# A change to a kernel

A Trainium2 kernel in Tile. Each change is traced through the code before it is run; then its result is given, and at the end why.

## The inputs

From the reference program:

~~~python
D_MODEL = 1024
BATCH = 1
SEQ = 512
DEPTH = 2
N_HEADS = 16
HEAD_DIM = D_MODEL // N_HEADS
D_FF = -(-8 * D_MODEL // (3 * 256)) * 256
N_A_LAYERS = DEPTH // 2
N_B_LAYERS = DEPTH - N_A_LAYERS
BLOCK = 128
ROPE_THETA = 10000.0
NORM_EPS = 1e-6
DILATED_BRANCHES = ((128, 1), (512, 4), (2048, 16))
N_A_LAYERS_2 = DEPTH // 2
N_B_LAYERS_2 = DEPTH - N_A_LAYERS_2
HG_HEADS = 8
HG_DIM = D_MODEL // HG_HEADS
HG_CHUNK = 32
SW_Q_HEADS = 16
SW_KV_HEADS = 4
SW_HEAD_DIM = D_MODEL // SW_Q_HEADS
SW_GROUP = SW_Q_HEADS // SW_KV_HEADS
SW_WINDOW = 128
REL_BUCKETS = 32
REL_MAX_DIST = 128
FFN_DIM = 2816
CONV_WIDTH = 3
ALPHA = (2.0 * DEPTH) ** 0.25
BETA = (8.0 * DEPTH) ** -0.25
LN_EPS = 1e-5
RMS_EPS = 1e-6
_drawn_inputs = setup_inputs
def setup_inputs(seed=0):
    out = dict(first_inputs(seed))
    for name, value in second_inputs(seed + 1).items():
        if name != "x":
            out[name + "_2"] = value
    return out
def setup_inputs(seed=0):
    import zlib
    import numpy as np
    out = dict(_drawn_inputs(seed))
    spreads = {}
    factors = {'norm_mix': 3.402,
     'norm_kv': 8.0,
     'norm_ffn': 3.038,
     'norm_final': 2.821,
     'hgrn_lb_logits_2': 4.947,
     'hgrn_gnorm_w_2': 29.438,
     'swa_sinks_2': 31.274,
     'rel_bias_2': 4.545,
     'ffn_conv_b_2': 8.0}
    for name, (base, spread) in spreads.items():
        noise = np.random.default_rng([zlib.crc32(name.encode()), seed]).standard_normal(out[name].shape)
        drawn = base * np.exp(spread * noise) if base else spread * noise
        out[name] = __import__('jax').numpy.asarray(drawn.astype(out[name].dtype))
    for name, factor in factors.items():
        out[name] = (out[name] * factor).astype(out[name].dtype)
    return out
~~~

## The kernel

This version passes the check below. Parts that the changes do not touch are left out, as marked.

~~~python
import math
from itertools import chain
import numpy as np
import concourse.bass as bass
from concourse import mybir
F32 = mybir.dt.float32
F32R = mybir.dt.float32r
I32 = mybir.dt.int32
U8 = mybir.dt.uint8
AF = mybir.ActivationFunctionType
ALU = mybir.AluOpType
PSUM = bass.MemoryType.PSUM
P = 128
S = 512
KT = 8
FT = 22
CHUNKS = ((0, 8), (8, 7), (15, 7))
ALPHA = 4.0 ** 0.25
LATE = 4
# ... lines 20 to 25 stand in the diff
def plan():
    out = []
    def cols(w, m, ks=range(KT), gain=None):
        out.append((w, [(k, m) for k in ks], gain))
    def rows(w, c, gain=None):
        for k0 in (0, 4):
            out.append((w, [(k, cc) for k in range(k0, k0 + 4) for cc in (c, c + 1)], gain))
    def late_out(w):
        for m in range(8):
            cols(w, m, range(LATE))
        for m0 in range(0, 8, LATE_M):
            out.append((w, [(k, m) for m in range(m0, m0 + LATE_M) for k in range(LATE, KT)], None))
    def gated(wa, ca, wb, cb, wd):
        for f0, nf in CHUNKS:
            for f in range(f0, f0 + nf):
                cols(wa, ca + f)
                cols(wb, cb + f)
            for m in range(8):
                cols(wd, m, range(f0, f0 + nf))
    for s in range(4):
        for c in (0, 1):
            cols("qkv", 2 * s + c)
        for c in (0, 1):
            cols("qkv", 8 + 2 * s + c)
        rows("qkv", 16 + 2 * s)
    late_out("o_a")
    gated("gate0", 0, "up0", 0, "down0")
# ... lines 53 to 59 stand in the diff
    gated("gate1", 0, "up1", 0, "down1")
    for g in range(5):
        if g:
            rows("hg_in", 14 + 2 * g)
            for c in (0, 1):
                cols("hg_in", 22 + 2 * g + c)
        if g < 4:
            for part in (0, 8):
                for c in (0, 1):
                    cols("hg_in", part + 2 * g + c)
    late_out("hg_out")
    gated("fi0", 0, "fi0", FT, "fo0")
    cols("skv", 0)
    rows("skv", 2)
    cols("skv", 1)
    for m in range(8):
        cols("swq", m)
# ... lines 77 to 134 left out
def _lay_out(x, norm_mix, w_qkv_a, w_o_a, norm_kv, w_kv, w_q_b, w_o_b, norm_ffn, w_gate, w_up, w_down,
# ... lines 136 to 138 left out
    mats = {
        "qkv": w_qkv_a[0], "o_a": w_o_a[0], "kv": w_kv, "q_b": w_q_b[0], "o_b": w_o_b[0],
# ... lines 141 to 148 left out
    for i, (name, tiles, _) in enumerate(blocks):
        m = mats[name]
        for t, (k, c) in enumerate(tiles):
            w[i, :, t * P:(t + 1) * P] = m[k * P:(k + 1) * P, c * P:(c + 1) * P]
    rows = {
# ... lines 154 to 157 left out
    for l in (0, 1):
        rows[f"ln_mix_g{l}"], rows[f"ln_mix_b{l}"] = ln_mix_g_2[l], ln_mix_b_2[l]
        rows[f"ln_ffn_g{l}"], rows[f"ln_ffn_b{l}"] = ln_ffn_g_2[l], ln_ffn_b_2[l]
        rows[f"cb{l}"] = ffn_conv_b_2[l]
        for t in range(3):
            rows[f"cw{l}{t}"] = ffn_conv_w_2[l, t]
    v = np.zeros((P, NVEC), np.float32)
    for n, (o, wd) in VOFF.items():
        v[:, o:o + wd] = rows[n].reshape(wd, P).T
    return {
        "xT": np.ascontiguousarray(x[0].T.reshape(KT, P, S).transpose(1, 0, 2)),
# ... lines 169 to 174 left out
    def next(self):
        self.i += 1
        return self.items[self.i % len(self.items)]
class Prog:
    def __init__(self, tc, A, out, stop=None):
        self.tc, self.nc, self.A, self.out, self.stop = tc, tc.nc, A, out, stop
    def defer(self, f):
        self.pend.append(f)
    def flush(self):
        pend, self.pend = self.pend, []
        for f in pend:
            f()
    def mm(self, out, l, r, start, stop=False):
        self.nc.tensor.matmul(out, lhsT=l, rhs=r, start=start, stop=True, skip_group_check=True)
    def warm(self, n):
        for _ in range(n):
            self.mm(self.bank[0][:, 0:P], self.ones, self.ones, True)
# ... lines 192 to 197 left out
    def w_dma(self, i):
        if i >= len(self.blocks):
            return
        nc, (name, tiles, gain) = self.nc, self.blocks[i]
        n = len(tiles) * P
        st = self.ring.tile([P, 1024], F32, name="wst", bufs=2)
        nc.sync.dma_start(out=st[:, 0:n], in_=self.A["w"][i, :, 0:n])
        if gain:
            k0 = tiles[0][0]
            nk = len(set(k for k, _ in tiles))
            g = self.vec(gain)[:, k0:k0 + nk]
            v = st[:, 0:n].rearrange("p (k c) -> p k c", k=nk)
            nc.gpsimd.tensor_tensor(out=v, in0=v, in1=g.unsqueeze(2).to_broadcast([P, nk, n // nk]), op=ALU.mult)
        self.staged[i] = st
    def w_room(self, pool, n):
        self.rooms.append((pool.tile([P, 1024], F32R, name=f"whi{n}", bufs=1), pool.tile([P, 1024], F32R, name=f"wlo{n}", bufs=1)))
    def w_hi(self):
# ... lines 215 to 218 left out
        while self.n_dma <= i:
# ... lines 220 to 222 left out
        self.split[i] = self.rooms.pop(0)
        self.nc.scalar.activation(out=self.split[i][0][:, 0:n], in_=self.staged[i][:, 0:n], func=AF.Copy)
    def w_lo(self, eng=None):
# ... lines 226 to 230 left out
        st, (hi, lo) = self.staged.pop(i), self.split[i]
        (eng or self.nc.vector).tensor_tensor(out=lo[:, 0:n], in0=st[:, 0:n], in1=hi[:, 0:n].bitcast(F32), op=ALU.subtract)
        while self.n_dma <= i + 2:
# ... lines 234 to 238 left out
        assert self.blocks[i][0] == name and i < self.n_lo, (i, self.blocks[i][0], name)
        return self.split[i]
    def w_free(self, n=1):
        for _ in range(n):
            self.rooms.append(self.split.pop(min(self.split)))
    def w_done(self, n, evac):
        self.w_free(n)
        for _ in range(n):
            self.w_hi()
        evac()
        for _ in range(n):
            self.w_lo()
    def mm3(self, out, lh, ll, rh, rl, start):
# ... lines 252 to 258 stand in the diff
            self.mm3(bank, hi[:, c], lo[:, c], rhs[0][:, k, :], rhs[1][:, k, :], t == 0)
# ... lines 260 to 266 stand in the diff
        for t, k in enumerate(ks):
            c = slice(t * P, (t + 1) * P)
            for (hi, lo), bank in zip(wa, banks):
                self.mm3(bank, hi[:, c], lo[:, c], rhs[0][:, k, :], rhs[1][:, k, :], t == 0)
            if mid and k == 6:
                mid()
        self.w_done(len(names), lambda: [evac(bank) for bank, evac in zip(banks, evacs)])
        yield
    def first_cols(self, names, rhs, banks, evacs, scaled=None, late=False):
        none = lambda bank: None
        yield from self.cols_n(names[:2], range(KT), rhs, banks[:2], (none, none))
        third = self.cols(names[2], range(KT), rhs, banks[2], none)
# ... lines 279 to 281 left out
        yield from third
# ... lines 283 to 285 left out
        for bank, evac in zip(banks, evacs):
            evac(bank)
        self.flush()
    def rows(self, name, lhs, banks, evac, grain=16):
        wb = [self.w_next(name), self.w_next(name)]
        for i in range(4):
            if i % 2 == 0:
                bank = banks.next()
            out = bank[:, 256 * (i % 2):256 * (i % 2) + 256]
            ts = slice(i * P, (i + 1) * P)
            for k in range(KT):
                hi, lo = wb[k // 4]
                c = slice((k % 4) * 256, (k % 4 + 1) * 256)
                xh, xl = lhs[0][:, k, ts], lhs[1][:, k, ts]
                self.mm(out, xh, hi[:, c], k == 0 and i % 2 == 0)
                self.mm(out, xl, hi[:, c], False)
                self.mm(out, xh, lo[:, c], False)
                if (k + 1) % grain == 0 and (i % 2 == 0 or k + 1 < KT):
                    yield
            if i % 2:
                ev = lambda: (evac(i - 1, bank[:, 0:256]), evac(i, bank[:, 256:512]))
                if i == 3:
                    self.w_done(2, ev)
                else:
                    ev()
                yield
    def half_unit(self, blk, rhs, bank, own=False):
        hi, lo = blk
        def f(k, cs):
            c = slice(k * P, (k + 1) * P)
# ... lines 316 to 318 left out
    def late_a(self, name, rhs, banks, evac, grain=4):
        for m in range(8):
            yield from self.cols(name, range(LATE), rhs, banks.next(), lambda b, m=m: evac(m, b), grain)
    def late_b(self, name, rhs, banks, evac, n=8 // LATE_M):
        for m0 in range(0, n * LATE_M, LATE_M):
            blk = self.w_next(name)
            for j in range(LATE_M):
                bank = banks.next()
                u = self.late_unit(blk, j, rhs, bank)
                for k in range(KT - LATE):
                    u(k, slice(0, S))
                if j == LATE_M - 1:
                    self.w_done(1, lambda: evac(m0 + j, bank))
                else:
                    evac(m0 + j, bank)
            yield
        self.flush()
    def late_ln(self, name, rhs, banks):
        def evac(m, bank):
            self.add_alpha(m, bank)
            self.ln_shift(m, banks)
        yield from self.late_a(name, rhs, banks, evac, 2 if name == "swo" else 4)
    def late_end(self, name, rhs, g, b):
        run(self.late_b(name, rhs, Ring(self.bank[0:6]), self.ln_add, 1))
        blks = [self.w_next(name) for _ in range(3)]
        units = [(LATE_M + LATE_M * i + j, KT - LATE, lambda bank, i=i, j=j: self.late_unit(blks[i], j, rhs, bank))
# ... lines 345 to 347 left out
    def late_unit(self, blk, j, rhs, bank):
        hi, lo = blk
        def f(k, cs):
            t = (KT - LATE) * j + k
            c = slice(t * P, (t + 1) * P)
            self.mm3(bank[:, 0:cs.stop - cs.start], hi[:, c], lo[:, c], rhs[0][:, LATE + k, cs], rhs[1][:, LATE + k, cs], k == 0)
        return f
    def weave(self, lin, n_lin, side, n_side, lead=0):
        done = 0
        for _ in range(lead):
            next(lin, None)
        for j in range(n_lin):
            next(lin, None)
            while done < n_side * (j + 1) // n_lin:
                next(side, None)
# ... lines 363 to 371 stand in the diff
        for h in (0, 1):
            own, oth = slice(64 * h, 64 * h + 64), slice(64 - 64 * h, 128 - 64 * h)
            nc.scalar.activation(out=t["sk"][h][own], in_=src[own], func=AF.Copy)
            self.defer(lambda h=h, own=own, oth=oth: nc.vector.tensor_tensor(
                out=t["sk"][h][oth], in0=src[own], in1=t["sk"][h][own].bitcast(F32), op=ALU.subtract))
    def pair_q(self, t, src):
        nc = self.nc
        for h in (0, 1):
            own, oth = slice(64 * h, 64 * h + 64), slice(64 - 64 * h, 128 - 64 * h)
            nc.scalar.activation(out=t["sq"][h][own], in_=src[own], func=AF.Copy)
            nc.vector.tensor_copy(out=t["sq"][h][oth], in_=src[own])
            self.defer(lambda h=h, own=own: nc.vector.tensor_tensor(
                out=t["ql"][own], in0=src[own], in1=t["sq"][h][own].bitcast(F32), op=ALU.subtract))
    def scores(self, out, t, h, lhs, ks, qs, start):
        own = slice(64 * h, 64 * h + 64)
        a = (t["sk"][h][:, ks], t["sq"][h][:, qs]), (t["sk"][h][own, ks], t["ql"][own, qs])
        for i, (k, q) in enumerate(a):
            self.mm(out, *((k, q) if lhs == "k" else (q, k)), start and i == 0)
    def split_act(self, dst, j, src, gain=None):
        nc = self.nc
        hi, lo = dst[0][:, j, :], dst[1][:, j, :]
        if gain is None:
            nc.scalar.activation(out=hi, in_=src, func=AF.Copy)
            self.defer(lambda: nc.vector.tensor_tensor(out=lo, in0=src, in1=hi.bitcast(F32), op=ALU.subtract))
        else:
            nc.scalar.activation(out=hi, in_=src, func=AF.Copy, scale=gain)
            self.defer(lambda: nc.vector.scalar_tensor_tensor(out=lo, in0=src, scalar=gain, in1=hi.bitcast(F32),
                                                              op0=ALU.mult, op1=ALU.subtract))
    def square_sum(self, m, src, eng):
# ... lines 401 to 403 left out
        else:
            sq = self.tmp.tile([P, S], F32, name="sq", bufs=3)
            nc.scalar.activation(out=sq, in_=src, func=AF.Square)
            self.defer(lambda: eng.tensor_tensor(out=self.acc, in0=self.acc, in1=sq, op=ALU.add))
    def rms_prep(self, m, gain):
        self.split_act(self.xn, m, self.x[:, m, :], self.vec(gain, m) if gain else None)
        self.square_sum(m, self.x[:, m, :], self.nc.gpsimd)
    def rsqrt(self, y, v, t):
# ... lines 412 to 414 left out
        yield
        for _ in range(3):
            ve.tensor_tensor(out=t, in0=y, in1=y, op=ALU.mult)
            yield
            ve.scalar_tensor_tensor(out=t, in0=t, scalar=-0.5, in1=v, op0=ALU.mult, op1=ALU.mult)
            yield
            ve.scalar_tensor_tensor(out=y, in0=t, scalar=1.5, in1=y, op0=ALU.add, op1=ALU.mult)
            yield
    def rms_stats(self):
        nc, bk, sm = self.nc, self.bank[7], self.small
        for i in range(4):
            self.mm(bk[:, 2 * i:2 * i + 2], self.acc[:, i * P:(i + 1) * P], self.ones[:, 0:2], i == 0)
        nc.vector.tensor_scalar(out=sm[:, 0:4], in0=bk[:, 0:8:2], scalar1=1.0 / 1024, scalar2=1e-6,
                                op0=ALU.mult, op1=ALU.add)
        run(self.rsqrt(self.r_tok, sm[:, 0:4], sm[:, 4:8]))
# ... lines 430 to 432 left out
    def rms_bcast(self):
        bk = self.bank[7]
        for i in range(4):
            self.mm(bk[:, i * P:(i + 1) * P], self.ones, self.dg[:, i, :], i == 0)
        self.nc.scalar.activation(out=self.r_bc, in_=bk, func=AF.Copy)
    def ln_shift(self, m, banks):
        nc = self.nc
        if m == 1:
            bk = banks.next()
            self.mm(bk, self.mean_w, self.x[:, 0, :], True)
            nc.scalar.activation(out=self.r_bc, in_=bk, func=AF.Copy)
        for j in {0: (), 1: (0, 1)}.get(m, (m,)):
            nc.gpsimd.tensor_tensor(out=self.x[:, j, :], in0=self.x[:, j, :], in1=self.r_bc, op=ALU.subtract)
    def ln_add(self, m, bank, cs=slice(0, S), direct=False):
        nc, x, n = self.nc, self.x[:, m, cs], cs.stop - cs.start
        nc.vector.tensor_tensor(out=x, in0=x, in1=bank[:, 0:n], op=ALU.add)
        self.flush()
        if direct:
            sq = self.tmp.tile([P, S], F32, name="sq", bufs=3)[:, 0:n]
            nc.scalar.activation(out=sq, in_=x, func=AF.Square)
            self.direct = (x, sq)
# ... lines 454 to 458 left out
        else:
            nc.gpsimd.tensor_tensor(out=acc1, in0=acc1, in1=x, op=ALU.add)
            sq = self.tmp.tile([P, S], F32, name="sq", bufs=3)[:, 0:n]
            nc.scalar.activation(out=sq, in_=x, func=AF.Square)
            self.defer(lambda: nc.vector.tensor_tensor(out=acc, in0=acc, in1=sq, op=ALU.add))
    def ln_stats(self, hf):
        nc, ve, bk = self.nc, self.nc.vector, self.bank[7]
        for i in (0, 1):
            ts, td = slice((2 * hf + i) * P, (2 * hf + i + 1) * P), slice(i * P, (i + 1) * P)
            for c, acc in ((0, self.acc1), (2, self.acc)):
                self.mm(bk[:, 4 * i + c:4 * i + c + 2], acc[:, ts], self.avg, i + c == 0)
                if self.direct:
                    self.mm(bk[:, 4 * i + c:4 * i + c + 2], self.direct[c // 2][:, td], self.avg, False)
# ... lines 472 to 475 left out
        yield
        ve.tensor_tensor(out=t, in0=m_, in1=m_, op=ALU.mult)
        yield
        ve.scalar_tensor_tensor(out=v, in0=ms, scalar=1e-5, in1=t, op0=ALU.add, op1=ALU.subtract)
        yield
        yield from self.rsqrt(r, v, t)
# ... lines 482 to 484 left out
        yield
        for i in (0, 1):
            ve.tensor_scalar(out=self.dg2[:, 2 * hf + i, :], in0=self.ident, scalar1=m_[:, i:i + 1], scalar2=None, op0=ALU.mult)
        yield
    def ln_bcast(self, hf):
        bk = self.bank[6 + hf]
        for a, d in ((0, self.dg), (256, self.dg2)):
            for i in (0, 1):
                self.mm(bk[:, a + i * P:a + (i + 1) * P], self.ones, d[:, 2 * hf + i, :], a + i == 0)
        cs = slice(256 * hf, 256 * hf + 256)
        self.nc.scalar.activation(out=self.acc[:, cs], in_=bk[:, 0:256], func=AF.Copy)
        self.nc.scalar.activation(out=self.r_bc[:, cs], in_=bk[:, 256:512], func=AF.Copy)
    def ln_apply(self, hf):
        nc, (g, b, split) = self.nc, self.ln_args
        cs = slice(256 * hf, 256 * hf + 256)
        ts = {}
        def scale(m):
# ... lines 502 to 560 left out
    def bridge(self, units, third, done, fill=()):
# ... lines 562 to 567 left out
        st = self.ln_stats(1)
# ... lines 569 to 580 left out
        for ks, us in ((range(1, 4), units[:2]), (range(4), units[2:]), (range(4, KT), units)):
            for k in ks:
# ... lines 583 to 593 left out
        run(rest)
        for k in range(KT):
# ... lines 596 to 600 left out
        for evac in done:
            self.w_hi()
            self.w_lo()
            evac()
    def ln_tail(self):
        rest, st = self.ln_rest, self.ln_stats(1)
        self.warm(6)
        for _ in range(3):
            next(rest)
        next(st)
        self.warm(14)
        for j, _ in enumerate(st):
# ... lines 613 to 615 left out
        run(rest)
        run(self.ln_apply(1))
    def add_res(self, m, bank):
        self.nc.vector.tensor_tensor(out=self.x[:, m, :], in0=self.x[:, m, :], in1=bank, op=ALU.add)
        self.flush()
    def add_alpha(self, m, bank):
        self.nc.vector.scalar_tensor_tensor(out=self.x[:, m, :], in0=self.x[:, m, :], scalar=ALPHA, in1=bank,
                                            op0=ALU.mult, op1=ALU.add)
        self.flush()
    def setup(self):
# ... lines 626 to 633 left out
        self.bank = [self.ps.tile([P, S], F32, name=f"bank{i}") for i in range(8)]
        self.vecs = f.tile([P, NVEC], F32, name="vecs")
        self.ident = f.tile([P, P], F32, name="ident")
        self.x = f.tile([P, KT, S], F32, name="x")
        self.xn = (f.tile([P, KT, S], F32R, name="xh"), f.tile([P, KT, S], F32R, name="xl"))
        nc.scalar.dma_start(out=self.vecs, in_=A["vecs"])
        nc.scalar.preload_act_table_set("natural_log_exp_and_others")
        for k in range(KT):
# ... lines 642 to 686 left out
    def rel_rows(self, heads):
        nc = self.nc
        for h in heads:
            bk = self.bank[3 + h % 2]
            self.mm(bk[:, 0:384], self.rel[:, h:h + 1].to_broadcast([33, P]), self.hot, True)
            r = self.tmp.tile([P, S], F32, name="sq", bufs=3)[:, 0:384]
            nc.scalar.activation(out=r, in_=bk[:, 0:384], func=AF.Copy)
            nc.sync.dma_start(out=self.A["rel_scratch"][h], in_=r)
    def stick(self):
        nc = self.nc
        lin, zr = Ring(self.bank[0:2] + self.bank[7:]), Ring(self.bank[2:6])
        with self.tc.tile_pool(name="stick", bufs=1) as pool:
            o = (pool.tile([P, KT, S], F32R, name="oh"), pool.tile([P, KT, S], F32R, name="ol"))
            identr, ntri = pool.tile([P, P], F32R, name="identr"), pool.tile([P, P], F32R, name="ntri")
            nones, causal = pool.tile([P, P], F32R, name="nones"), pool.tile([P, P], F32R, name="causal")
            consts = []
            for t, n in ((ntri, "ntri"), (causal, "causal")):
                e = pool.tile([P, S], F32, name="e", bufs=2)
                self.load_const(e[:, 0:P], n)
                consts.append((t, e[:, 0:P]))
            qk, vs = {}, {}
            def ev_q(s, c):
# ... lines 709 to 715 stand in the diff
                def f(bank):
                    t = self.tmp.tile([P, S], F32, name="sq", bufs=3)
                    nc.vector.tensor_tensor(out=t, in0=bank, in1=self.r_bc, op=ALU.mult)
                    self.pair_k(qk[2 * s + c], t)
                return f
            def ev_v(s):
                def f(i, bank):
                    nc.scalar.activation(out=vs[s][:, i, :], in_=bank, func=AF.Copy,
                                         scale=self.r_tok[:, i:i + 1])
                return f
            def group(s):
                vs[s] = pool.tile([P, 4, 256], F32, name="v", bufs=2)
                ev = [ev_q(s, 0), ev_q(s, 1), ev_k(s, 0), ev_k(s, 1)]
                if s == 0:
                    yield from self.first_cols(("qkv",) * 3, self.xn, self.bank[2:5], ev[:3], late=True)
                    nc.vector.tensor_copy(out=identr, in_=self.ident)
                    nc.vector.tensor_scalar(out=nones, in0=self.ones, scalar1=-1.0, scalar2=None, op0=ALU.mult)
# ... lines 733 to 740 stand in the diff
            UOFF, UW = (0, 384, 768), (384, 384, 512)
            JOFF = {2: 0, 3: 256, 1: 384, 0: 768}
            units = [(p, u) for p in range(8) for u in range(3)]
            st = {}
            def s1(p, u):
                if u == 0:
                    st[p] = [(pool.tile([P, 1280], F32R, name=f"sph{h}"), pool.tile([P, 1280], F32R, name=f"spl{h}"),
                              pool.tile([P, 1280], F32, name=f"w{h}")) for h in (0, 1)]
                banks = [zr.next(), zr.next()]
                st[p, u] = banks
                for n, (j, o0) in enumerate(UN[u]):
                    for h in (0, 1):
                        self.scores(banks[h][:, o0:o0 + S - P * j], qk[p], h, "k", slice(P * j, P * j + P), slice(P * j, S), n == 0)
                for n, (j, o0) in enumerate(UN[u]):
                    for h in (0, 1):
                        self.mm(banks[h][:, o0:o0 + P], identr, causal, False)
                W, off = UW[u], UOFF[u]
                es = st[p, u, "e"] = []
                for h in (0, 1):
                    e = pool.tile([P, S], F32, name="e", bufs=2)
                    nc.scalar.activation(out=e[:, 0:W], in_=banks[h][:, 0:W], func=AF.Abs)
                    nc.scalar.activation(out=e[:, 0:W], in_=e[:, 0:W], func=AF.Exp, scale=-1.0)
                    nc.scalar.activation(out=e[:, 0:W], in_=e[:, 0:W], func=AF.Ln, bias=1.0)
                    es.append(e)
            def s1b(p, u):
                W, off, banks = UW[u], UOFF[u], st[p, u]
                for h, e in enumerate(st.pop((p, u, "e"))):
                    sp = pool.tile([P, S], F32, name="sp", bufs=2)
                    nc.vector.scalar_tensor_tensor(out=sp[:, 0:W], in0=banks[h][:, 0:W], scalar=0.0, in1=e[:, 0:W],
                                                   op0=ALU.max, op1=ALU.add)
                    hi, lo, _ = st[p][h]
                    nc.vector.tensor_copy(out=hi[:, off:off + W], in_=sp[:, 0:W])
                    nc.vector.tensor_tensor(out=lo[:, off:off + W], in0=sp[:, 0:W], in1=hi[:, off:off + W].bitcast(F32),
                                            op=ALU.subtract)
            def s2(p, u):
                banks = st.pop((p, u))
                W, off = UW[u], UOFF[u]
                for h in (0, 1):
                    for j, o0 in UN[u]:
                        for part in (0, 1):
                            sp = st[p][h][part]
                            n = S - P * j
                            self.mm(banks[h][:, o0:o0 + n], ntri, sp[:, JOFF[j]:JOFF[j] + n], False)
                            for jj in range(j + 1, 4):
                                n = S - P * jj
                                b0 = o0 + P * (jj - j)
                                self.mm(banks[h][:, b0:b0 + n], nones, sp[:, JOFF[jj]:JOFF[jj] + n], False)
                for h in (0, 1):
                    nc.scalar.activation(out=st[p][h][2][:, off:off + W], in_=banks[h][:, 0:W], func=AF.Exp)
            def s3(p):
                v = vs[p // 2]
                ob = self.bank[6]
                for n, j in enumerate((0, 1, 2, 3)):
                    for h in (0, 1):
                        hv = (2 * (p % 2) + h) * 64
                        self.mm(ob[64 * h:64 * h + 64, P * j:S], v[:, j, hv:hv + 64],
                                st[p][h][2][:, JOFF[j]:JOFF[j] + S - P * j], n == 0)
                nc.scalar.activation(out=o[0][:, p, :], in_=ob, func=AF.Copy)
                nc.vector.tensor_tensor(out=o[1][:, p, :], in0=ob, in1=o[0][:, p, :].bitcast(F32), op=ALU.subtract)
# ... lines 800 to 807 left out
            def steps(a, b):
                for t in range(a, b):
                    step(t)
                    yield
            run(group(0))
            for s in range(1, 4):
                self.weave(chain(values(s - 1), group(s)), 12, steps(6 * s - 6, 6 * s), 6)
            self.weave(chain(values(3), self.late_a("o_a", o, lin, self.add_res)), 4 + LATE_N, steps(18, 26), 8)
            def fin(m, bank):
                self.add_res(m, bank)
                self.rms_prep(m, "norm_ffn0")
            run(self.late_b("o_a", o, Ring(self.bank[0:6]), fin))
    def swiglu(self, l, gain_next):
        nc = self.nc
        lin = Ring(self.bank[0:6])
        with self.tc.tile_pool(name="ffn", bufs=1) as pool:
            h = (pool.tile([P, 8, S], F32R, name="hh"), pool.tile([P, 8, S], F32R, name="hl"))
            hold = {}
            def ev_g(bank):
# ... lines 827 to 830 left out
                self.flush()
# ... lines 832 to 838 left out
            for ci, (f0, nf) in enumerate(CHUNKS):
                evs = [e for i in range(nf) for e in ((f"gate{l}", ev_g), (f"up{l}", ev_u(i)))]
                if ci == 0:
                    run(self.first_cols([n for n, _ in evs[:3]], self.xn, [lin.next() for _ in range(3)],
                                        [e for _, e in evs[:3]]))
                    evs = evs[3:]
                for n, e in evs:
                    run(self.cols(n, range(KT), self.xn, lin.next(), e))
                def ev(m):
                    def f(bank):
                        self.add_res(m, bank)
# ... lines 850 to 852 left out
                self.flush()
                d = f"down{l}"
                run(self.cols_n((d, d), range(nf), h, (lin.next(), lin.next()), (ev(0), ev(1))))
                for m in range(2, 8):
                    run(self.cols(d, range(nf), h, lin.next(), ev(m)))
                self.flush()
    def dilated(self):
        nc = self.nc
        lin, zr, tr = Ring(self.bank[0:2] + self.bank[7:]), Ring(self.bank[2:4]), Ring(self.bank[4:6])
        nc.scalar.preload_act_table_set("natural_log_exp_and_others")
        with self.tc.tile_pool(name="dil", bufs=1) as pool:
            o = (pool.tile([P, KT, S], F32R, name="oh"), pool.tile([P, KT, S], F32R, name="ol"))
            cosr = pool.tile([P, S], F32, name="cosr")
            sinr = pool.tile([P, S], F32, name="sinr")
# ... lines 867 to 916 stand in the diff
                    nc.vector.tensor_tensor_reduce(out=pr[h][:, 0:W], in0=banks[h][:, 0:W],
                                                   in1=lnc[:, 384 - P * i:S], scale=1.0, scalar=NEG,
                                                   op0=ALU.add, op1=ALU.max, accum_out=sm[:, h:h + 1])
                nc.vector.tensor_scalar(out=sm[:, 2:4], in0=sm[:, 0:2], scalar1=-1.0, scalar2=None, op0=ALU.mult)
                for h in (0, 1):
                    nc.scalar.activation(out=pr[h][:, 0:W], in_=pr[h][:, 0:W], func=AF.Exp, bias=sm[:, 2 + h:3 + h],
                                         accum_out=sm[:, 4 + h:5 + h])
                st[p, i] = (pr, sm, W)
            def dn(p, i):
                pr, sm, W = st[p, i]
                nc.vector.reciprocal(out=sm[:, 4:6], in_=sm[:, 4:6])
                for h in (0, 1):
                    nc.vector.tensor_scalar(out=pr[h][:, 0:W], in0=pr[h][:, 0:W], scalar1=sm[:, 4 + h:5 + h], scalar2=None,
                                            op0=ALU.mult)
            def d2(p, i):
                pr, _, _ = st.pop((p, i))
                for h in (0, 1):
# ... lines 934 to 948 stand in the diff
                        self.mm(ob[64 * h:64 * h + 64, P * j:S], v[:, j, hv:hv + 64],
                                st[p][h][:, WOFF[j]:WOFF[j] + S - P * j], j == 0)
                nc.scalar.activation(out=o[0][:, p, :], in_=ob, func=AF.Copy)
                nc.vector.tensor_tensor(out=o[1][:, p, :], in0=ob, in1=o[0][:, p, :].bitcast(F32), op=ALU.subtract)
            def steps(a, b):
                for t in range(a, b):
                    if LAG <= t < len(units) + LAG:
                        d2(*units[t - LAG])
                    if t < len(units):
                        d1(*units[t])
                    if 1 <= t <= len(units):
                        dn(*units[t - 1])
# ... lines 961 to 970 stand in the diff
            run(self.late_b("o_b", o, Ring(self.bank[0:6]), fin))
    def hgrn(self):
        nc = self.nc
        lin = Ring(self.bank[0:3])
        with self.tc.tile_pool(name="hgrn", bufs=1) as pool:
            o = (pool.tile([P, KT, S], F32R, name="oh"), pool.tile([P, KT, S], F32R, name="ol"))
            eye = pool.tile([P, P], U8, name="eye")
            lvl = pool.tile([P, 7, 64], U8, name="lvl")
            nc.vector.tensor_copy(out=eye, in_=self.ident)
            t = pool.tile([P, S], F32, name="a", bufs=2)
            self.load_const(t[:, 0:448], "lvl")
            nc.vector.tensor_copy(out=lvl.rearrange("p a b -> p (a b)"), in_=t[:, 0:448])
# ... lines 983 to 985 left out
            def ev_q(g, c):
                def f(bank):
                    self.flush()
# ... lines 989 to 994 left out
            def ev_f(g, c):
                hh = 2 * g + c
                def f(bank):
                    self.flush()
# ... lines 999 to 1009 left out
            def ev_v(g):
                def f(i, bank):
                    nc.scalar.activation(out=hd[g]["v"][:, i, :], in_=bank, func=AF.Copy,
                                         scale=self.r_tok[:, i:i + 1])
                return f
            def ev_g(g, c):
                def f(bank):
                    self.flush()
# ... lines 1018 to 1024 left out
            def group(g):
                hd[g] = {n: pool.tile([P, 2, S], F32, name="h" + n, bufs=2) for n in "qk"}
                hd[g]["t"] = pool.tile([P, 2, S], F32, name="ht", bufs=2)
                ev = [ev_q(g, 0), ev_q(g, 1), ev_f(g, 0), ev_f(g, 1)]
                if g == 0:
                    yield from self.first_cols(("hg_in",) * 3, self.xn, self.bank[2:5], ev[:3])
                    for m in range(KT):
                        nc.vector.scalar_tensor_tensor(out=self.x[:, m, :], in0=self.x[:, m, :],
                                                       scalar=self.vec("norm_final", m), in1=self.r_bc,
                                                       op0=ALU.mult, op1=ALU.mult)
                for e in ev[3 if g == 0 else 0:]:
                    yield from self.cols("hg_in", range(KT), self.xn, lin.next(), e)
            def rest(g):
                hd[g]["v"] = pool.tile([P, 4, 256], F32, name="hv", bufs=1)
                hd[g]["g"] = pool.tile([P, 2, S], F32, name="hg", bufs=1)
                yield from self.rows("hg_in", self.xn, lin, ev_v(g))
                for c in (0, 1):
                    yield from self.cols("hg_in", range(KT), self.xn, lin.next(), ev_g(g, c))
            def scan(g):
                self.flush()
# ... lines 1045 to 1050 left out
                for h in (0, 1):
                    bk = ring.next()
                    for i in range(4):
                        ts = slice(P * i, P * i + P)
                        self.mm(bk[:, ts], k[:, h, ts], q[:, h, ts], i == 0)
                    bks.append(bk)
# ... lines 1057 to 1060 left out
                yield
# ... lines 1062 to 1064 left out
                for l in range(9):
                    w = 1 << l
                    bk = ring.next()
                    self.flush()
                    if l < 7:
                        for h in (0, 1):
                            for i in range(4):
                                c0 = 256 * h + 64 * i
                                r = q[:, h, P * i:P * i + P].rearrange("p (b two w) -> p b two w", two=2, w=w)[:, :, 1, :]
                                self.mm(bk[:, c0:c0 + 64].rearrange("p (b w) -> p b w", w=w), k[:, h, P * i:P * i + P], r,
                                        h + i == 0)
                    elif l == 7:
                        for h in (0, 1):
                            for i in (0, 1):
                                c0 = 256 * h + P * i
                                self.mm(bk[:, c0:c0 + P], k[:, h, 256 * i:256 * i + P], q[:, h, 256 * i + P:256 * i + 256],
                                        h + i == 0)
                    else:
                        for h in (0, 1):
                            bk = ring.next()
                            for i in (0, 1):
                                self.mm(bk[:, 256 * i:256 * i + 256], k[:, h, P * i:P * i + P], q[:, h, 256:S], i == 0)
                            nc.scalar.activation(out=so2[:, h].rearrange("p b c -> p (b c)"), in_=bk, func=AF.Copy)
                    if l < 8:
                        qv = qf.rearrange("p (n two w) -> p n two w", two=2, w=w)
                        kv = kf.rearrange("p (n two w) -> p n two w", two=2, w=w)
                        tv = T.rearrange("p (n two) -> p n two", two=2)
                        n = 512 // w
                        nc.gpsimd.tensor_tensor(out=kv[:, :, 0, :], in0=kv[:, :, 0, :],
# ... lines 1094 to 1107 left out
                ob = [self.bank[6], self.bank[7]]
# ... lines 1109 to 1119 left out
                for h in (0, 1):
                    sq = self.tmp.tile([P, S], F32, name="sq", bufs=3)
# ... lines 1122 to 1148 left out
    def conv_ffn(self, l, last, fill=()):
        nc = self.nc
        lin = Ring(self.bank[0:6])
        with self.tc.tile_pool(name="cffn", bufs=1) as pool:
# ... lines 1153 to 1174 left out
            for ci, (f0, nf) in enumerate(CHUNKS):
                evs = [e for i in range(nf) for e in (ev_a(f0 + i), ev_b(f0 + i, i))]
                if ci == 0:
                    banks = [lin.next() for _ in range(3)]
# ... lines 1179 to 1184 left out
                def ev(m):
# ... lines 1186 to 1206 left out
    def window(self):
        nc = self.nc
        lin, zr, tr = Ring(self.bank[0:2]), Ring(self.bank[2:4] + [self.bank[5], self.bank[7]]), self.bank[4]
        with self.tc.tile_pool(name="win", bufs=1) as pool:
# ... lines 1211 to 1222 left out
            qs, st = {}, {}
# ... lines 1224 to 1230 left out
            def ev_v(i, bank):
                nc.scalar.activation(out=v[:, i, :], in_=bank, func=AF.Copy)
# ... lines 1233 to 1237 left out
            def d1(p, i):
                q, kv = qs[p], p // 2
                j0 = max(i - 1, 0)
                W = (i - j0 + 1) * P
                if i == 0:
                    st[p] = pool.tile([P, 2, 4, 256], F32, name="wT", bufs=2)
                banks = (zr.next(), zr.next())
                for h in (0, 1):
                    hs = slice(64 * h, 64 * h + 64)
# ... lines 1247 to 1249 left out
                for h in (0, 1):
                    sk = sink[:, 2 * p + h:2 * p + h + 1]
# ... lines 1252 to 1260 left out
            def dn(p, i):
                pr, sm, W = st[p, i]
# ... lines 1263 to 1266 left out
            def d2(p, i):
                pr, _, _ = st.pop((p, i))
                j0 = max(i - 1, 0)
                W = P * (i + 1 - j0)
# ... lines 1271 to 1273 left out
                dst = st[p].rearrange("p h j c -> p h (j c)")[:, :, 256 * i + P - W:256 * i + P]
# ... lines 1275 to 1279 left out
            def d3(p):
                ob, kv = self.bank[6], p // 2
# ... lines 1282 to 1289 left out
            def steps(a, b):
                for t in range(a, b):
                    if WLAG <= t < len(units) + WLAG:
                        d2(*units[t - WLAG])
                    if t < len(units):
                        d1(*units[t])
                    if 1 <= t <= len(units):
                        dn(*units[t - 1])
                    if t > WLAG and units[t - WLAG - 1][1] == 3:
                        d3(units[t - WLAG - 1][0])
                    yield
# ... lines 1301 to 1333 left out
                tc.tile_pool(name="tmp", bufs=2) as self.tmp, tc.tile_pool(name="ps", bufs=1, space=PSUM) as self.ps:
# ... lines 1335 to 1367 left out
def run(g):
    for _ in g:
        pass
# ... lines 1371 to 1385 left out
~~~

## The check

Each version is built for the chip and then run in the instruction-level simulator with its race detector on. The run must end, and the outputs must be finite and agree with the reference within bounds. A version can fail by a data race, a semaphore race, a deadlock, NaN or inf, wrong values, a read of memory that it has not written, or a refusal by the build. The simulator fills memory that was never written with NaN and refuses most reads of bytes that still belong to an earlier tile. Tile gives a tile its slot at its first write; tiles of one tag take their slots in the order in which the code first writes them, while other ready work may be reordered; a deadlock over slots is found when the kernel is built.

## Change 1, to the kernel above

~~~diff
--- before.py
+++ after.py
@@ -20,6 +20,9 @@
 LATE_M = 2
 LAG = 2
 WLAG = 3
+DUE = 2
+LEAD = 3
+RG = 4
 LATE_N = 8 * (1 + (LATE > 4))
 NEG = -1.0e30
 BIG = -(2.0 ** 100)
@@ -53,7 +56,6 @@
     for s in range(4):
         for c in (0, 1):
             cols("kv", 2 * s + c, gain="norm_kv")
-        for c in (0, 1):
             cols("q_b", 2 * s + c, gain="norm_mix1")
         rows("kv", 8 + 2 * s, gain="norm_kv")
     late_out("o_b")
@@ -252,7 +254,7 @@
         self.mm(out, lh, rh, start)
         self.mm(out, ll, rh, False)
         self.mm(out, lh, rl, False)
-    def cols(self, name, ks, rhs, bank, evac, grain=4):
+    def cols(self, name, ks, rhs, bank, evac, grain=4, then=None):
         hi, lo = self.w_next(name)
         for t, k in enumerate(ks):
             c = slice(t * P, (t + 1) * P)
@@ -260,7 +262,8 @@
             if (t + 1) % grain == 0 and t + 1 < len(ks):
                 yield
         self.w_done(1, lambda: evac(bank))
-        self.flush()
+        if then:
+            then()
         yield
     def cols_n(self, names, ks, rhs, banks, evacs, mid=None):
         wa = [self.w_next(n) for n in names]
@@ -363,9 +366,9 @@
                 done += 1
         run(lin)
         run(side)
-    def pair_tiles(self, pool, bufs):
-        t = {n: [pool.tile([P, S], F32R, name=f"{n}{h}", bufs=bufs) for h in (0, 1)] for n in ("sk", "sq")}
-        t["ql"] = pool.tile([P, S], F32R, name="ql", bufs=bufs)
+    def pair_tiles(self, make):
+        t = {n: [make(f"{n}{h}") for h in (0, 1)] for n in ("sk", "sq")}
+        t["ql"] = make("ql")
         return t
     def pair_k(self, t, src):
         nc = self.nc
@@ -709,7 +712,7 @@
                 def f(bank):
                     t = self.tmp.tile([P, S], F32, name="sq", bufs=3)
                     nc.vector.scalar_tensor_tensor(out=t, in0=bank, scalar=0.125, in1=self.r_bc, op0=ALU.mult, op1=ALU.mult)
-                    qk[2 * s + c] = self.pair_tiles(pool, 3)
+                    qk[2 * s + c] = self.pair_tiles(lambda n: pool.tile([P, S], F32R, name=n, bufs=3))
                     self.pair_q(qk[2 * s + c], t)
                 return f
             def ev_k(s, c):
@@ -733,8 +736,7 @@
                     for t, e in consts:
                         nc.vector.tensor_copy(out=t, in_=e)
                 for e in ev[3 if s == 0 else 0:]:
-                    yield from self.cols("qkv", range(KT), self.xn, lin.next(), e)
-                    self.flush()
+                    yield from self.cols("qkv", range(KT), self.xn, lin.next(), e, then=self.flush)
             def values(s):
                 yield from self.rows("qkv", self.xn, lin, ev_v(s), 8)
             UN = (((2, 0), (3, 256)), ((1, 0),), ((0, 0),))
@@ -867,50 +869,64 @@
             lnc = pool.tile([P, S], F32, name="lnc")
             for t, n in ((cosr, "cos"), (sinr, "sin"), (lnc, "lncount")):
                 self.load_const(t, n)
-            qkv, st = {}, {}
+            qk, vs, st, due = {}, {}, {}, []
             def scaled():
                 nc.vector.tensor_tensor(out=cosr, in0=cosr, in1=self.r_bc, op=ALU.mult)
                 nc.vector.tensor_tensor(out=sinr, in0=sinr, in1=self.r_bc, op=ALU.mult)
-            def ev_rope(dst, c, scale):
+            def tiles(p):
+                if p % 3 < 2:
+                    return self.pair_tiles(lambda n: pool.tile([P, S], F32R, name=n, bufs=2))
+                room = iter([o[i][:, m, :] for m in (7, 6, 5) for i in (0, 1)])
+                return self.pair_tiles(lambda n: next(room))
+            def tick(n=1):
+                self.flush()
+                for e in due:
+                    e[0] -= n
+                while due and due[0][0] <= 0:
+                    due.pop(0)[1]()
+            def ev_rope(p, part):
                 def f(bank):
-                    d = dst[:, c, :]
+                    scale = 0.125 if part else 1.0
+                    if not part:
+                        qk[p] = tiles(p)
                     t2 = pool.tile([P, S], F32, name="t2", bufs=2)
                     t3 = pool.tile([P, S], F32, name="t3", bufs=2)
+                    d = self.tmp.tile([P, S], F32, name="sq", bufs=3)
                     nc.vector.scalar_tensor_tensor(out=t2, in0=bank, scalar=scale, in1=sinr, op0=ALU.mult, op1=ALU.mult)
                     for a in range(0, P, 32):
                         nc.sync.dma_start(out=t3[a:a + 32, :], in_=t2[a ^ 32:(a ^ 32) + 32, :])
                     nc.vector.scalar_tensor_tensor(out=d, in0=bank, scalar=scale, in1=cosr, op0=ALU.mult, op1=ALU.mult)
                     nc.gpsimd.tensor_tensor(out=d, in0=d, in1=t3, op=ALU.add)
+                    due.append([DUE, lambda: (self.pair_q if part else self.pair_k)(qk[p], d)])
                 return f
             def ev_v(s):
                 def f(i, bank):
-                    nc.scalar.activation(out=qkv[s][2][:, i, :], in_=bank, func=AF.Copy,
+                    nc.scalar.activation(out=vs[s][:, i, :], in_=bank, func=AF.Copy,
                                          scale=self.r_tok[:, i:i + 1])
                 return f
             def group(s):
-                q = pool.tile([P, 2, S], F32, name="q", bufs=2)
-                k = pool.tile([P, 2, S], F32, name="k", bufs=2)
-                qkv[s] = (q, k, pool.tile([P, 4, 256], F32, name="v", bufs=2))
-                ev = [("kv", ev_rope(k, 0, 1.0)), ("kv", ev_rope(k, 1, 1.0)), ("q_b", ev_rope(q, 0, 0.125)),
-                      ("q_b", ev_rope(q, 1, 0.125))]
+                ev = [(n, ev_rope(2 * s + c, part)) for c in (0, 1) for part, n in enumerate(("kv", "q_b"))]
                 if s == 0:
                     yield from self.first_cols([n for n, _ in ev[:3]], self.xn, self.bank[2:5], [e for _, e in ev[:3]],
                                                scaled)
                 for n, e in ev[3 if s == 0 else 0:]:
                     yield from self.cols(n, range(KT), self.xn, lin.next(), e, 2)
             def values(s):
-                yield from self.rows("kv", self.xn, lin, ev_v(s))
+                vs[s] = pool.tile([P, 4, 256], F32, name="v", bufs=2)
+                yield from self.rows("kv", self.xn, lin, ev_v(s), RG)
+            def ticked(pieces):
+                for _ in pieces:
+                    tick()
+                    yield
             WOFF = (0, 512, 1024, 1536)
             units = [(p, i) for p in range(8) for i in range(4)]
             def d1(p, i):
-                q, k, _ = qkv[p // 2]
-                c, W = p % 2, P * (i + 1)
+                W = P * (i + 1)
                 if i == 0:
-                    st[p] = [pool.tile([P, 1920], F32, name=f"wT{h}", bufs=2) for h in (0, 1)]
+                    st[p] = [pool.tile([P, 1664], F32, name=f"wT{h}", bufs=2) for h in (0, 1)]
                 banks = (zr.next(), zr.next())
                 for h in (0, 1):
-                    hs = slice(64 * h, 64 * h + 64)
-                    self.mm(banks[h][:, 0:W], q[hs, c, P * i:P * i + P], k[hs, c, 0:W], True)
+                    self.scores(banks[h][:, 0:W], qk[p], h, "q", slice(0, W), slice(P * i, P * i + P), True)
                 sm = pool.tile([P, 6], F32, name="sm", bufs=3)
                 pr = [pool.tile([P, S], F32, name=f"pr{h}", bufs=LAG + 1) for h in (0, 1)]
                 for h in (0, 1):
@@ -934,15 +950,15 @@
                     bk = tr.next()
                     for j in range(i + 1):
                         nc.tensor.transpose(bk[:, P * j:P * j + P], pr[h][:, P * j:P * j + P], self.ident)
-                    dst = st[p][h].rearrange("p (j c) -> p j c", j=5)[:, 0:i + 1, P * i:P * i + P] if i < 3 else \
-                        st[p][h][:, P * i:P * i + 384 * 4].rearrange("p (j c) -> p j c", j=4)[:, :, 0:P]
+                    at = 256 if i == 3 else 0
+                    dst = st[p][h][:, P * i - at:P * i - at + 384 * (i + 1)].rearrange("p (j c) -> p j c", c=384)[:, :, at:at + P]
                     src = bk[:, 0:P * i + P].rearrange("p (j c) -> p j c", c=P)
                     if h:
                         nc.vector.tensor_copy(out=dst, in_=src)
                     else:
                         nc.scalar.activation(out=dst, in_=src, func=AF.Copy)
             def d3(p):
-                v, ob = qkv[p // 2][2], self.bank[6]
+                v, ob = vs[p // 2], self.bank[6]
                 for j in range(4):
                     for h in (0, 1):
                         hv = (2 * (p % 2) + h) * 64
@@ -961,10 +977,12 @@
                     if t > LAG and units[t - LAG - 1][1] == 3:
                         d3(units[t - LAG - 1][0])
                     yield
-            run(group(0))
+            run(ticked(group(0)))
+            tick(DUE)
             for s in range(1, 4):
-                self.weave(chain(values(s - 1), group(s)), 18 - 2 * (s == 1), steps(8 * s - 8, 8 * s), 8, 2 * (s == 1))
-            self.weave(chain(values(3), self.late_a("o_b", o, lin, self.add_res)), 2 + LATE_N, steps(24, 33 + LAG), 9 + LAG)
+                self.weave(ticked(chain(values(s - 1), group(s))), 24 - LEAD * (s == 1), steps(8 * s - 8, 8 * s), 8, LEAD * (s == 1))
+            tick(DUE)
+            self.weave(chain(values(3), self.late_a("o_b", o, lin, self.add_res)), 8 + LATE_N, steps(24, 33 + LAG), 9 + LAG)
             def fin(m, bank):
                 self.add_res(m, bank)
                 self.rms_prep(m, "norm_ffn1")
~~~

### Trace

1. Hunks in order.
- Constants `DUE = 2`, `LEAD = 3`, `RG = 4`.
- `plan`: kv and q_b column blocks alternate per `c`.
- `cols`: the closing `self.flush()` goes; an optional `then()` replaces it.
- `pair_tiles` takes a maker; five F32R [P, S] tiles per pair.
- `stick`: same tiles, `bufs=3`; `then=self.flush` on the qkv columns.
- `dilated`: rope result goes to a `"sq"` tile `d` (`bufs=3`), then through `due` to `pair_k`/`pair_q`. Tiles use tags sk0, sk1, sq0, sq1, ql (`bufs=2`), or `o[i][:, 7/6/5]` when `p % 3 == 2`. `rows` gets grain 4.
- `d1`: `scores` instead of one matmul; `wT` 1920 to 1664.
- `d2`: new `dst`. `d3`: `vs`.
- Driver: `ticked`, `tick(DUE)`, new weave counts.

2. Plan order. `ev` is kv(2s), q_b(2s), kv(2s+1), q_b(2s+1), which matches the merged loop in `plan`; the name assert in `w_next` holds.

3. What did the flush in `cols` carry? `w_done` runs `evac()`, then `w_lo()`, and the flush then emitted whatever the evac deferred. Callers without `then`:
- `late_a`: `add_res` and `add_alpha` flush themselves; `ln_shift` defers nothing.
- `first_cols` ends with `self.flush()`.
- `dilated`: `ev_rope` defers nothing; `tick` flushes.
- `swiglu` gate/up loop: `ev_g` holds a flush, and `self.flush()` stands before the down `cols_n`. The down loop ends with `self.flush()`, and each `add_res` flushes the previous deferral.
- `hgrn`: `ev_q`, `ev_f`, `ev_g` and `scan` open with `self.flush()`. After the last `ev_g(g, 1)` no printed flush follows until `scan` or the next evac. Whether `ev_g` defers anything is left out.
- `conv_ffn` and `window`: evacs and readers are left out.

4. Is the flush in `stick` doubled or lost? The old code flushed inside `cols` and again after the yield. The new one flushes once before the yield, so `ql` and the low halves of `sk` are emitted at the same point as before.

5. Yield counts in `dilated`. `cols` with grain 2 yields at t+1 = 2, 4, 6 and at the end: 4, so 16 per group. `rows` with grain 4: even i yields at k+1 = 4 and 8; odd i yields at 4 and after its evac. That is 8, total 24, agreeing with `24 - LEAD * (s == 1)` plus lead 3. The last weave has 8 + 8×1 = 16 = `8 + LATE_N`, where `LATE_N` = 8.

6. Start-up. `first_cols` runs three evacs after its last printed yield, so `due` holds k0, q0, k1, each at 2. The fourth `cols` ticks: tick 1 lowers them to 1, tick 2 emits all three pairs, tick 3 flushes their deferred halves. Its evac takes the fourth `"sq"` tile, in slot 0, and k0's readers have all been emitted by then. Tick 4 leaves q1 at 1. `tick(DUE)` emits `pair_q` for q1. Its deferred `ql` is flushed by the first lead tick, before `d1(0,0)`.

7. Steady timing. In `weave`, step n runs once `8*(j+1)//n_lin` exceeds n. For s = 2, 3 a step follows every third yield: steps at yields 3, 6, …, 24. The evacs fall at yields 12, 16, 20, 24. An entry appended before yield y drops to 1 at tick y, is emitted at y+1 and flushed at y+2. So k(2s) is at 13/14, q(2s) at 17/18, k(2s+1) at 21/22, and q(2s+1) at ticks 1/2 of the next weave. Pair 2s+1 is first read at step 4 of that weave, well after. For s = 1, `n_lin` = 21 and steps fall at j+1 = 3, 6, 8, 11, 14, 16, 19, 21, that is yields 6, 9, 11, 14, 17, 19, 22, 24. At most two `d` tiles are live in this steady state, within three slots.

8. Are two slots enough for the pair tags? Pool users are p = 0, 1, 3, 4, 6, 7, alternating slots.
- p = 3 replaces p = 0: first write at yield 21 of s = 1; `d1(0,3)` ran at yield 14.
- p = 4 replaces p = 1: yield 13 of s = 2; pair 1 ended in s = 1.
- p = 6 replaces p = 3: yield 13 of s = 3; pair 3 ended in s = 2.
- p = 7 replaces p = 4: `sk` at yield 21 of s = 3; `d1(4,3)` is step 19, yield 12.
Every earlier reader precedes the write that needs its slot, so no slot cycle forms.

9. Do the borrowed `o` columns collide? The room order is sk0 = oh[7], sk1 = ol[7], sq0 = oh[6], sq1 = ol[6], ql = oh[5]. Pair 2 is read at steps 8 to 11. Pair 5's k is written at yield 21 of s = 2, after step 11 at yield 12. Pair 5's q is written at ticks 1/2 of s = 3 and read at steps 20 to 23. `d3(p)` fires at t = 4p + 6: `d3(5)` at 26, `d3(6)` at 30, `d3(7)` at 34, all after step 23, and inside `steps(24, 35)`. Each `d3` rewrites all 128 partitions of both halves. `late_a` reads `o[:, 0:4]` only, finished at t = 18. Tile orders these accesses from the slices.

10. Scores. With `lhs == "q"` the first matmul is `sq[h][:, qs]` against `sk[h][:, ks]`: own half q_hi·k_hi, other half q_hi·k_lo. The second adds `ql[own]`·k_hi. `start and i == 0` gives one start per bank. All halves are written by `pair_k` and `pair_q`; dtypes are F32R on both sides, and the `sk[h][oth]` write takes both inputs at `own`.

11. `wT` indices. The reader takes `WOFF[j]` = 512j with width 512 − 128j, so query tile i of key j sits at 512j + 128(i − j) = 384j + 128i. The writer puts block j at `P*i - at + 384j + at`, the same address. Slice ends: i = 0: 384; i = 1: 896; i = 2: 256 + 1152 = 1408; i = 3: 128 + 1536 = 1664. The last equals the tile width, and `at:at + P` = 256:384 stays within c = 384. The last read is 1536:1664, written by i = 3, j = 3.

12. `v` slots. `vs[s]` is first written in `values(s)`. `vs[2]` replaces `vs[0]` early in s = 3, and its last reader `d3(1)` was at t = 10. For s = 1, `d3(0)` is step 6 at yield 22, after `values(0)` ends at yield 8. In the last weave `d3(6)` at t = 30 falls at j+1 = 11, after yield 8.

13. Space per partition. Removed: q and k, 2 × 2 × 4096 = 16384 B, and `wT` 4 × 1024 = 4096 B. Added: 5 × 2 × 2048 = 20480 B. The net change is 0 B.

14. Weighing. The printed lines show no fault: counts agree, `wT` fits exactly, slots cycle and space is unchanged. The riskiest new access is pair 5 living in `o[:, 5:8]`, closed by `d3(5)` firing at t = 26 through `units[t - LAG - 1][1] == 3`, after the last read at step 23. The remaining exposure is the removed flush in the unprinted evacs of `hgrn`, `conv_ffn` and `window`. The forecast is a pass.

Verdict before the run: it passes the check (chance of passing: 80 in 100).

### Result

The version read memory that it had not written, or went out of bounds.

~~~text
RuntimeError: Attempt to read data for sbuf tensor ql_6323 (id: 591) accessed memory that's potentially conflicting with
  - ql_5668 (line 878, 
~~~

## Trying a fix

The message, cut after "line 878,", says that a read of ql_6323 meets bytes still owned by ql_5668. Line 878 is the two-slot maker in `tiles`; the names are likely pairs 7 and 4, which share a slot. The `tick(DUE)` after the loop flushes first and then emits `pair_q` for pair 7, whose `ql` writes are only deferred. The last weave is not wrapped in `ticked`. With 11 steps over 16 pieces, 11*8//16 = 5, so step 28, `d1(7, 0)`, comes at yield 8, the end of `values(3)`. The first `add_res` flush belongs to yield 9. The change brought in this deferral. A repair can flush between that tick and the weave. After `group(0)` the lead ticks flush in time, so that place needs nothing.

~~~diff
--- before.py
+++ after.py
@@ -983,4 +983,5 @@
                 self.weave(ticked(chain(values(s - 1), group(s))), 24 - LEAD * (s == 1), steps(8 * s - 8, 8 * s), 8, LEAD * (s == 1))
             tick(DUE)
+            self.flush()
             self.weave(chain(values(3), self.late_a("o_b", o, lin, self.add_res)), 8 + LATE_N, steps(24, 33 + LAG), 9 + LAG)
             def fin(m, bank):
~~~

Both halves of pair 7's `ql` are now written before step 24, and the last reader of pair 4, `d1(4, 3)`, stands at step 19, so the slot is free. The flush adds no tile and leaves every yield count alone. What remains is the flush taken out of `cols`: the left-out evacs of `hgrn`, `conv_ffn` and `window` might have relied on it, and this fault would have hidden that. A pass is likely. Chance of passing: 84 in 100.

The patched version passed the check.

The pass confirms that flushing before the last weave removes the refused read, and that the removed flush in `cols` leaves no fault that this check finds; the patched version was not run on a chip. The patch cures the fault and gives up only the chance to queue pair 7's two `ql` subtractions inside that weave. Wrapping the last weave in `ticked` would also flush in time. That ql_6323 is pair 7's tile follows from the pass, since the added flush emits only that pair's deferred `ql` writes; that ql_5668 is pair 4's stays an inference from the two slots of the tag.

## Why change 1 failed

The rule comes from the code and the check's statement: a deferred write is emitted only at the next `flush`, and the simulator refuses most reads of bytes that still belong to an earlier tile. In the kernel before the change nothing was pending here: `ev_rope` of `dilated` emitted its writes in the evac itself and deferred none.

A chip would be harmed too: queries 0:128 of pair 7 would get a stale low-order score term. Its size against the bounds is not run.

The trace in hindsight. Step 7 went wrong: "q(2s+1) at ticks 1/2 of the next weave". It does not hold for s = 3, since the last weave has no ticks.

Step 6 asked who flushes after the first `tick(DUE)`, but no step asked the same of the second. Step 3's "`tick` flushes" missed that the flush precedes the `due` calls. Step 10's "All halves are written by `pair_k` and `pair_q`" ignored when the deferred halves are emitted, and step 8 timed only `sk` for p = 7.

Step 12 already used the last weave's schedule; the same sum would have shown the read ahead of its flush.

The yield counts of step 5, the `wT` indices of step 11, the `d3` times of step 9 and the space sum of step 13 recount correctly. Step 14's "no fault" is false. Its remaining exposure, the flush removed from `cols`, showed no fault when the patched version passed.

To carry over. Where writes are queued by `defer` and emitted by a later `flush`, find the flush that precedes the first read for the last item as well, especially when the closing loop drops the wrapper that flushed on every yield. Check whether a helper flushes before or after the calls that defer.
